# A change to a kernel

A Trainium2 kernel in raw Bass. Each change is traced through the code before it is run; then its result is given, and at the end why.

## The inputs

From the reference program:

~~~python
D_MODEL = 1024
BATCH = 1
SEQ = 1024
DEPTH = 2
P_DIM = 256
N_MIXERS = 2
CONV_WIDTH = 3
M_HEADS = 4
QK_HEAD = D_MODEL // 2 // M_HEADS
V_HEAD = D_MODEL // M_HEADS
QK_DIM = M_HEADS * QK_HEAD
V_DIM = M_HEADS * V_HEAD
MLSTM_IN = 2 * QK_DIM + 2 * V_DIM + 2 * M_HEADS
CHUNK = 64
D_FF = 2816
EPS = 1e-6
N_CONV_LAYERS = (DEPTH + 1) // 2
N_MLSTM_LAYERS = DEPTH // 2
kernel_name = "hybrid_shortconv_mlstm_convglu_sandwich"
_drawn_inputs = setup_inputs
def setup_inputs(seed: int = 0) -> dict:
    key = jax.random.key(seed)
    ks = jax.random.split(key, 24)
    def nrm(k, shape, scale):
        return jax.random.normal(k, shape, jnp.float32) * scale
    def gain(k, shape):
        return 1.0 + 0.05 * jax.random.normal(k, shape, jnp.float32)
    forget_bias = jnp.linspace(3.0, 6.0, M_HEADS, dtype=jnp.float32)
    gate_bias = jnp.concatenate([
        nrm(ks[12], (N_MLSTM_LAYERS, M_HEADS), 0.1),
        forget_bias[None, :] + nrm(ks[13], (N_MLSTM_LAYERS, M_HEADS), 0.1)], axis=-1)
    return {
        "x": nrm(ks[0], (BATCH, SEQ, D_MODEL), 1.0),
        "p": nrm(ks[1], (DEPTH, BATCH, SEQ, P_DIM), 1.0),
        "norm_mix_pre": gain(ks[2], (DEPTH, D_MODEL)),
        "norm_mix_post": gain(ks[3], (DEPTH, D_MODEL)),
        "norm_ffn_pre": gain(ks[4], (DEPTH, D_MODEL)),
        "norm_ffn_post": gain(ks[5], (DEPTH, D_MODEL)),
        "sc_w_in": nrm(ks[6], (N_CONV_LAYERS, D_MODEL, 3 * D_MODEL), D_MODEL ** -0.5),
        "sc_w_conv": nrm(ks[7], (N_CONV_LAYERS, CONV_WIDTH, D_MODEL), CONV_WIDTH ** -0.5),
        "sc_w_out": nrm(ks[8], (N_CONV_LAYERS, D_MODEL, D_MODEL), D_MODEL ** -0.5),
        "ml_w_in": nrm(ks[9], (N_MLSTM_LAYERS, D_MODEL, MLSTM_IN), D_MODEL ** -0.5),
        "ml_gate_bias": gate_bias,
        "ml_head_norm": gain(ks[10], (N_MLSTM_LAYERS, V_DIM)),
        "ml_w_out": nrm(ks[11], (N_MLSTM_LAYERS, V_DIM, D_MODEL), V_DIM ** -0.5),
        "ffn_w_up": nrm(ks[14], (DEPTH, D_MODEL, 2 * D_FF), D_MODEL ** -0.5),
        "ffn_w_conv": nrm(ks[15], (DEPTH, CONV_WIDTH, D_FF), CONV_WIDTH ** -0.5),
        "ffn_w_down": nrm(ks[16], (DEPTH, D_FF, D_MODEL), D_FF ** -0.5),
        "ple_norm_gate": gain(ks[17], (DEPTH, D_MODEL)),
        "ple_w_gate": nrm(ks[18], (DEPTH, D_MODEL, D_MODEL), D_MODEL ** -0.5),
        "ple_w_proj": nrm(ks[19], (DEPTH, P_DIM, D_MODEL), P_DIM ** -0.5),
        "ple_norm_out": gain(ks[20], (DEPTH, D_MODEL)),
    }
def setup_inputs(seed=0):
    import zlib
    import numpy as np
    out = dict(_drawn_inputs(seed))
    spreads = {}
    factors = {'ple_norm_gate': 3.884}
    for name, (base, spread) in spreads.items():
        noise = np.random.default_rng([zlib.crc32(name.encode()), seed]).standard_normal(out[name].shape)
        drawn = base * np.exp(spread * noise) if base else spread * noise
        out[name] = __import__('jax').numpy.asarray(drawn.astype(out[name].dtype))
    for name, factor in factors.items():
        out[name] = (out[name] * factor).astype(out[name].dtype)
    return out
~~~

## The kernel

This version passes the check below. Parts that the changes do not touch are left out, as marked.

~~~python
import concourse.bass as bass
from concourse import mybir
from contextlib import ExitStack
FP32 = mybir.dt.float32
FP32R = mybir.dt.float32r
ALU = mybir.AluOpType
ACT = mybir.ActivationFunctionType
P = 128
D = 1024
SEQ = 1024
DEPTH = 2
PD = 256
# ... lines 13 to 20 left out
DT = D // P
SLOTS = 8
RAWS = 4
# ... lines 24 to 33 left out
        self.groups = []
        self.keys = []
        self.block0 = []
        self.at = {}
        self.used0 = []
        self.z0 = []
        self.blocks = self.used = self.z = 0
    def add(self, key, k):
        self.at[key] = len(self.groups)
# ... lines 43 to 57 left out
def make_plan():
    plan = Plan()
    for layer in range(DEPTH):
        for part in range(2):
# ... lines 62 to 65 left out
        for part in range(PARTS):
# ... lines 67 to 88 left out
    def next(self, name, k=1):
        self.n[name] = self.n.get(name, 0) + k
        return self.sems[name], self.value(name)
# ... lines 92 to 108 left out
def decoder_kernel(nc, x, p, norm_mix_pre, norm_mix_post, norm_ffn_pre, norm_ffn_post, sc_w_in, sc_w_conv,
                   sc_w_out, ml_w_in, ml_gate_bias, ml_head_norm, ml_w_out, ffn_w_up, ffn_w_conv, ffn_w_down,
                   ple_norm_gate, ple_w_gate, ple_w_proj, ple_norm_out, tables, out):
    plan = make_plan()
    ctx = ExitStack()
    with ctx:
        def sb(name, shape, dt=FP32):
            return ctx.enter_context(nc.sbuf_tensor(name, shape, dt))
        S = {name: ctx.enter_context(nc.semaphore(name)) for name in SEMS}
# ... lines 118 to 132 left out
        rs = sb("rs", [P, SEQ])
# ... lines 134 to 142 left out
        core = sb("core", [P, 2562])
        psum = ctx.enter_context(nc.psum_tensor("psum", [P, 8, BLOCKW], FP32))
# ... lines 145 to 176 left out
        c2 = small[:, 4:8]
        c2_pre = small[:, 8:16]
# ... lines 179 to 200 left out
        def half(h):
            return slice(h * HALF, (h + 1) * HALF)
        def x_bank(e):
            return e % 6 if e < 8 else 4 + e % 2
        def block_source(key, k, i=0):
# ... lines 206 to 238 left out
        def stages(e):
            e.start()
            for layer in range(DEPTH):
                kinds = ("c", "u", "b") if layer == 0 else ("qk", "v", "o")
                for part in range(2):
                    mix0, mix1 = (layer, "mix", part, 0), (layer, "mix", part, 1)
                    a, b, o = [(layer, kind, part) for kind in kinds]
                    if layer == 1 and part == 0:
                        e.empty(a, 1)
                        e.gates()
                    else:
                        e.empty(a, 0)
                        e.splits(b)
                        e.empty(a, 1)
                    e.empty(b, 0)
                    if layer == 0:
                        e.splits(o)
# ... lines 256 to 261 left out
                    e.splits(mix0)
                    e.splits(mix1)
                    e.empty(o, 1)
                    if part == 0:
# ... lines 266 to 268 left out
                        e.splits((layer, kinds[0], 1))
# ... lines 270 to 274 left out
                feed_part(e, layer, 1)
                e.loop(LOOPED, lambda: feed_part(e, layer, LOOP0))
                feed_part(e, layer, PARTS - 1)
# ... lines 278 to 289 stand in the diff
            e.empty(gate1, 0)
# ... lines 291 to 296 stand in the diff
            for n, step in enumerate(e.empty_steps(gate1, 1)):
                step()
                e.add_squares()
                if n < 4:
                    e.out_copy(0, 4 + n)
# ... lines 302 to 307 stand in the diff
        def first_blocks(e):
            return {7: range(0, 4), 9: range(4, 6), 11: range(6, 8)}.get(e, ())
        def by_vector(h, b):
            return h == 1 and b in (5, 7)
        def out_copies(h, b):
            done = [by_vector(q // 8, q % 8) for q in range(8 * h + b + 1)]
            return done.count(False), done.count(True)
        def feed_part(e, layer, part):
            ups, (down0, down1) = body_keys(layer, part)[:-2], body_keys(layer, part)[-2:]
            for up, nxt in zip(ups, ups[1:] + [down0]):
                if up != (layer, "up", 0, 0):
                    e.empty(up, 0)
                    e.splits(nxt)
                    if nxt == down0:
                        e.splits(down1)
                    e.empty(up, 1)
            if part < PARTS - 1:
# ... lines 325 to 327 left out
                e.splits((layer, "up", part + 1, 0))
                e.empty(down1, 1)
        def boundary(e, layer, done, key0, key1, post):
            pair = done[1] != "gate"
            proj = key0[1] == "gate"
            work, blocks = {k: [] for k in range(DT)}, {}
            if pair:
                e.empty(done[:3] + (0,), 0)
            e.empty(done, 0)
            e.sums_read(c2)
            e.diagonal(c2)
            if pair:
                first, second = e.empty_steps(done[:3] + (0,), 1), e.empty_steps(done, 1)
                work[0] += first[:1]
                work[1] += first[1:2]
                work[2] += first[2:]
# ... lines 344 to 377 stand in the diff
                    or (key[1] == "down" and key[2] == PARTS - 1))
        class Common:
            def __init__(self, engine, compute):
# ... lines 381 to 388 stand in the diff
                    self.i = i
                    self.c.enter(i)
                    body()
                self.i = 0
                self.c.leave(trips)
            def split(self, key, k):
                pass
            def sums_read(self, factors):
                pass
            def diagonal(self, factors):
# ... lines 399 to 407 stand in the diff
            def add_squares(self):
                pass
            def last_terms(self, h):
                pass
            def out_copy(self, h, b):
                pass
        with nc.Block() as block:
            @block.sync
            def _(sp):
                def load(key, k, i=0):
                    b = plan.block0[plan.at[key]] + k
# ... lines 419 to 421 left out
                    dst = raw[:, b % RAWS, :]
                    if len(src.shape) == 3:
                        dst = dst.rearrange("p (s c) -> p s c", s=2)
                    sp.dma_start(dst, src).then_inc(raw_in[b % RAWS], 16)
                def group(key, i=0):
                    for k in range(plan.groups[plan.at[key]]):
# ... lines 428 to 434 left out
                for w, v in enumerate(NORMS):
# ... lines 436 to 459 left out
                for layer in range(DEPTH):
# ... lines 461 to 469 left out
                    sp.wait_ge(S["bank_free"], 8 * plan.at[(layer, "up", 0, 0)] + 1)
# ... lines 471 to 491 left out
            def _(pe):
                c = Counts(S)
                def bank_free(key, h, t):
                    pe.wait_ge(S["bank_free"], 4 * plan.fill(key, h) + t + 1)
                def gemm(key, h, i=0, ready=None, extra=None, order=None, hold=None):
                    n, fill = plan.at[key], plan.fill(key, h)
                    b0, K = plan.block0[n], plan.groups[n]
                    src_hi, src_lo = (z_hi, z_lo) if key[1] in ("mix", "down", "proj") else (x_hi, x_lo)
                    seen = -1
                    for item in order or [(k, t) for k in range(K) for t in range(4)]:
                        if callable(item):
                            item()
                            continue
                        k, t = item
                        if k > seen:
                            seen = k
                            if extra:
                                extra(k)
                            if h == 0:
                                pe.wait_ge(S["w_lo"], i * PER_PART["w_lo"] + b0 + k + 1)
                            if ready:
                                ready(k)
                        slot = (b0 + k) % SLOTS
                        if k == 0:
                            if fill >= 2:
                                pe.wait_ge(S["bank_free"], i * PER_PART["bank_free"] + 4 * (fill - 2) + t + 1)
                            if hold and t in hold:
                                hold[t]()
                        for step, (w, m) in enumerate(((w_hi, src_hi), (w_hi, src_lo), (w_lo, src_hi))):
                            if key[1] == "v":
                                left, right = m[:, k, h * HALF + t * P:h * HALF + (t + 1) * P], w[:, slot, :]
                            else:
                                left, right = w[:, slot, t * P:(t + 1) * P], m[:, k, half(h)]
                            ins = nc.tensor.matmul(psum[:, 4 * (fill % 2) + t, :], left, right,
                                                   start=(k == 0 and step == 0), stop=(k == K - 1 and step == 2))
                        if k == K - 1:
# ... lines 528 to 538 stand in the diff
                    layer, kind, part, g = key
                    per = 4 if kind == "mix" else 2
                    maker = {("mix", 0): "b", ("mix", 1): "o"}.get((kind, layer))
                    def ready(k):
                        m = plan.at[(layer, maker, part) if maker else (layer, "up", part, k // 2)]
                        pe.wait_ge(S["z_ready"], i * PER_PART["z_ready"] + plan.z0[m] + h * per + k % per + 1)
                    return ready
                def group(key, i=0):
                    for h in range(2):
                        gemm(key, h, i)
                def pair(key, i=0):
                    for h in range(2):
                        gemm(key, h, i, z_ready(key, h, i))
                        gemm(key[:3] + (1,), h, i)
                def norm_sums(h, bank, adds):
                    pe.wait_ge(S["sq_sum"], adds)
                    for j in range(4):
                        ins = nc.tensor.matmul(psum[:, bank, j:j + 1], sq[:, h, j * P:(j + 1) * P], ones[:, 0:1],
                                               start=True, stop=True)
                    ins.then_inc(*c.up("norm_col"))
                def norm_spread(bank):
                    pe.wait_ge(*c.next("norm_diag"))
                    nc.tensor.matmul(psum[:, bank, :], ones[:, :], diag, start=True, stop=True).then_inc(
                        *c.up("norm_row"))
                def rs_read(k):
                    pe.wait_ge(S["rs"], k)
# ... lines 565 to 570 left out
                def turn(nth, done, key0, key1):
                    layer = done[0]
                    first = done[:3] + (0,) if done[1] != "gate" else None
                    proj = key0[1] == "gate"
                    adds, norms = 28 * nth, 2 + 4 * nth
                    def x_ready(h):
                        return lambda k: pe.wait_ge(S["x_ready"], 2 * DT * nth + DT * h + k + 1)
                    def p_read(count):
                        pe.wait_ge(S["p_lo"], 4 * layer + count)
                    def post0(k):
                        if k == (2 if first else 3):
                            bank_free(done, 0, 3)
                            norm_sums(0, 7 if first else 3, adds + (7 if first else 10))
                        if k == (3 if first else 4):
                            norm_spread(7 if first else 3)
                    def post1(k):
                        if first and proj and k == 5:
# ... lines 588 to 600 stand in the diff
                    if first:
                        gemm(first, 0, ready=z_ready(first, 0))
                        gemm(done, 0)
# ... lines 604 to 630 stand in the diff
                        for k in range(DT):
                            for step, (w, m) in enumerate(((zf_hi, x_hi), (zf_hi, x_lo), (zf_lo, x_hi))):
# ... lines 633 to 642 stand in the diff
                    for src, bank in ((rows, 4), (rows2, 6)):
                        for ch in range(CH):
                            ins = nc.tensor.transpose(psum[:, bank + ch // 4, (ch % 4) * P:(ch % 4 + 1) * P],
                                                      src[:, ch * P:(ch + 1) * P], ident[:, :])
                            if ch % 4 == 3:
                                ins.then_inc(*c.up("gate_t"))
                def core_step(part, h):
                    s = 4 * h
                    def step(k):
                        if k == 0:
                            bank_free((1, "v", part), h, 3)
# ... lines 654 to 666 left out
                        if k <= 7:
                            ch, j = 4 * h + k // 2, k % 2
                            cols = slice(ch * P, (ch + 1) * P)
                            head = 2 * part + j
# ... lines 671 to 673 left out
                            for place, row in ((2, head), (3, 32 + head)):
# ... lines 675 to 687 left out
                def behind_core(key, h, step, following=None):
                    order = [(k, 0) for k in range(4)] + [lambda: step(9)] + [(k, t) for k in (0, 1) for t in (1, 2)]
                    rest = [(k, t) for k in range(DT) for t in range(4) if (k, t) not in order]
# ... lines 691 to 712 left out
                def with_x(k):
                    if k == 2:
                        norm_spread(6)
# ... lines 716 to 722 left out
                at = 0
                for j, r in enumerate((P, 66, 66)):
                    ins = nc.tensor.transpose(psum[:, 7, at:at + r], us[0:r, 0, j * P:(j + 1) * P], ident[0:r, 0:r])
                    at += r
# ... lines 727 to 732 left out
                gemm((0, "c", 0), 0, extra=with_x)
                pe.wait_ge(S["xin_ready"], 2 * CH)
                gemm((0, "c", 0), 1, order=late(DT, (2, 3), lambda: norm_spread(7), lambda: rs_read(2)))
                for part in range(2):
                    for kind in ("c", "u", "b")[1 - part:]:
                        group((0, kind, part))
                    if part == 0:
                        pair((0, "mix", part, 0))
                for layer in range(DEPTH):
                    if layer == 1:
                        for part in range(2):
                            if part == 0:
# ... lines 745 to 751 stand in the diff
                            gemm((1, "v", part), 1, extra=step0)
                            step0(8)
                            behind_core((1, "o", part), 0, step0, step1)
                            step1(8)
                            behind_core((1, "o", part), 1, step1)
                            if part == 0:
                                pair((1, "mix", part, 0))
                    turn(3 * layer, (layer, "mix", 1, 1), (layer, "up", 0, 0), (layer, "up", 0, 1))
                    pair((layer, "down", 0, 0))
# ... lines 761 to 765 left out
                    turn(3 * layer + 1, (layer, "down", PARTS - 1, 1), (layer, "gate", 0), (layer, "proj", 0))
                    group((layer, "proj", 1))
# ... lines 768 to 770 left out
                adds = 28 * 5 + 10
                def out_turn(h, r):
                    for tb in range(4):
# ... lines 774 to 777 left out
                        for j in range(4):
                            f = 4 * r + j
                            if tb == 0:
                                pe.wait_ge(S["x_new"], 2 * DT * 5 + DT * h + f + 1)
                            dst = psum[:, bank, j * P:(j + 1) * P]
                            nc.tensor.matmul(dst, x_hi[:, f, cols], ident_r[:, :], start=True, stop=False)
                            nc.tensor.matmul(dst, x_lo[:, f, cols], ident_r[:, :], start=False, stop=False)
                            ins = nc.tensor.matmul(dst, y[:, f, cols], ident[:, :], start=False, stop=True)
# ... lines 786 to 804 left out
            def _(act):
                class Scalar(Common):
                    norms = 0
                    def banks(self, key, h, t):
                        self.eng.wait_ge(S["bank_free"], self.i * PER_PART["bank_free"] + 4 * plan.fill(key, h) + t + 1)
# ... lines 810 to 828 left out
                    def split(self, key, k):
# ... lines 830 to 832 left out
                        if old >= 0:
                            m = max(g for g in range(len(plan.groups)) if plan.block0[g] <= old)
                            kk = old - plan.block0[m]
                            if plan.groups[m] == SLOTS and kk < SLOTS - 1:
                                self.eng.wait_ge(S["block_used"], self.i * PER_PART["block_used"] + plan.used0[m] + kk + 1)
                            else:
                                self.eng.wait_ge(S["acc"], self.i * PER_PART["acc"] + 4 * plan.fill(plan.keys[m], 1) + 4)
# ... lines 840 to 843 left out
                    def row(self, dst):
# ... lines 845 to 847 left out
                        nc.scalar.activation(dst, psum[:, bank, :], ACT.Copy).then_inc(*self.c.up("rs"))
                    def sums_read(self, factors):
                        n = self.c.n.get("norm_col", 0)
                        act.wait_ge(*self.c.next("norm_col"))
                        nc.scalar.activation(c1[:, n % 2, :], psum[:, NORM_BANKS[2 + n], 0:4], ACT.Copy).then_inc(
                            *self.c.up("norm_c1"))
                    def factors_read(self, dst):
                        self.row(dst)
                    def square(self, src, h, t):
                        dst = sq[:, h, :]
                        if t > 0:
                            n = self.c.n.get("sq_sum", 0)
                            dst = sqt[n % 3]
# ... lines 861 to 863 left out
                        self.nc.activation(dst, src, ACT.Square).then_inc(*self.c.up("sq_tmp"))
                    def z_part(self, zt, h, b):
                        self.eng.wait_ge(*self.c.next("act_prod"))
                        self.nc.activation(z_hi[:, zt, half(h)], us[:, b, :], ACT.Copy).then_inc(*self.c.up("z_hi"))
                    def empty_steps(self, key, h):
                        def branch(t):
                            self.banks(key, h, t)
                            self.square(y[:, 4 * key[3] + t, half(h)], h, 4 * key[3] + t)
                        def gated(t):
                            if t < 4:
                                self.banks(key, h, t)
                                nc.scalar.activation(v_tmp[:, t % 2, :], v_tmp[:, t % 2, :], ACT.Sigmoid).then_inc(
                                    *self.c.up("sig"))
                            if t > 0:
                                act.wait_ge(*self.c.next("gated"))
                                self.square(y[:, 3 + t, half(h)], h, 3 + t)
                        if key[1] == "gate":
                            return [lambda t=t: gated(t) for t in range(5)]
                        return [lambda t=t: branch(t) for t in range(4)]
                    def empty(self, key, h, between=None):
# ... lines 884 to 893 left out
                        elif kind == "gate":
                            for t in range(4):
                                self.banks(key, h, t)
                                nc.scalar.activation(y[:, t, half(h)], y[:, t, half(h)], ACT.Sigmoid).then_inc(
# ... lines 898 to 917 left out
                    def renew(self, layer, which, h, work, key, blocks):
                        for k in range(DT):
# ... lines 920 to 922 left out
                            nc.scalar.activation(x_hi[:, k, half(h)], xn[:, k % 2, :], ACT.Copy).then_inc(
# ... lines 924 to 933 left out
                    def p_split(self, h):
                        for f in range(2):
                            act.wait_ge(*self.c.next("p_t"))
                            nc.scalar.activation(z_hi[:, f, half(h)], psum[:, 4 + f, :], ACT.Copy).then_inc(
                                *self.c.up("p_hi"))
                    def gates(self):
                        act.wait_ge(S["gate_step"], GATE_ABS)
                        a = y[0:4, 3, :]
                        nc.scalar.activation(a, a, ACT.Exp, scale=-1.0).then_inc(*self.c.up("gate_e"))
                        act.wait_ge(*self.c.now("gate_e"))
                        nc.scalar.activation(a, a, ACT.Ln, bias=1.0).then_inc(*self.c.up("gate_e"))
                        act.wait_ge(S["gate_step"], GATE_ROWS_DONE)
                        for dst, src, scale in ((rows[32:36, :], y[0:4, 1, :], 1.0), (rows[64:68, :], y[0:4, 2, :], 1.0),
                                                (rows2[32:36, :], y[0:4, 5, :], -1.0)):
                            nc.scalar.activation(dst, src, ACT.Exp, scale=scale).then_inc(*self.c.up("gate_e"))
# ... lines 949 to 975 left out
            def _(dve):
                class Vector(Common):
                    squared = []
                    def acc(self, key, h, t):
                        self.eng.wait_ge(S["acc"], self.i * PER_PART["acc"] + 4 * plan.fill(key, h) + t + 1)
                        return psum[:, 4 * (plan.fill(key, h) % 2) + t, :]
# ... lines 982 to 985 left out
                    def start(self):
                        for e in range(2 * CH):
# ... lines 988 to 999 left out
                                                    ALU.subtract).then_inc(*self.c.up("xin_ready"))
                            for k in first_blocks(e):
                                self.split((0, "c", 0), k)
# ... lines 1003 to 1011 stand in the diff
                                                factors.unsqueeze(2).to_broadcast([P, 4, P]),
                                                ALU.mult).then_inc(*self.c.up("norm_diag"))
# ... lines 1014 to 1020 stand in the diff
                        self.eng.wait_ge(*self.c.next("w_hi"))
                        g = gain_of(key, k)
                        w, hi = raw[:, b % RAWS, :], w_hi[:, b % SLOTS, :].bitcast(FP32)
# ... lines 1024 to 1040 left out
                    def empty_steps(self, key, h):
                        c, v = self.c, nc.vector
                        def branch(t):
                            bank = self.acc(key, h, t)
                            tile = y[:, 4 * key[3] + t, half(h)]
                            dve.wait_ge(*c.now("bank_free", 3))
                            v.tensor_tensor(tile, bank, tile, ALU.add).then_inc(*c.up("bank_free"))
                            self.squared.append((h, 4 * key[3] + t))
                        def gated(t):
                            if t < 4:
                                bank = self.acc(key, h, t)
                                dve.wait_ge(*c.now("gated"))
                                v.tensor_tensor(v_tmp[:, t % 2, :], bank, rs[:, half(h)], ALU.mult).then_inc(
                                    *c.up("bank_free"))
                            if t > 0:
                                tile = y[:, 3 + t, half(h)]
                                dve.wait_ge(*c.next("sig"))
                                v.tensor_tensor(tile, v_tmp[:, (t - 1) % 2, :], tile, ALU.mult).then_inc(
                                    *c.up("gated"))
                                self.squared.append((h, 3 + t))
                        if key[1] == "gate":
                            return [lambda t=t: gated(t) for t in range(5)]
                        return [lambda t=t: branch(t) for t in range(4)]
                    def empty(self, key, h, between=None):
                        self.drain(key, h, between)
                        if between and key[1] != "up":
                            between()
                    def drain(self, key, h, between):
# ... lines 1069 to 1076 left out
                        elif kind in ("mix", "down"):
                            for t in range(4):
                                bank = self.acc(key, h, t)
                                tile = y[:, 4 * key[3] + t, half(h)]
                                if key[2] == 0:
                                    w.tensor_copy(tile, bank).then_inc(*c.up("bank_free"))
                                else:
                                    wait(*c.now("bank_free", 3))
                                    w.tensor_tensor(tile, bank, tile, ALU.add).then_inc(*c.up("bank_free"))
                        elif kind == "proj":
                            for t in range(4):
                                bank = self.acc(key, h, t)
                                tile = y[:, 4 * key[2] + t, half(h)]
                                if key[2] == 0:
                                    wait(*c.next("sig"))
                                    w.tensor_tensor(tile, bank, tile, ALU.mult).then_inc(*c.up("bank_free"))
                                    self.add_squares()
                                    self.squared.append((h, t))
                                else:
                                    w.tensor_copy(tile, bank).then_inc(*c.up("bank_free"))
                            self.add_squares()
                        elif kind == "gate":
                            wait(*c.now("x_t"))
                            for t in range(4):
                                bank = self.acc(key, h, t)
                                w.tensor_tensor(y[:, t, half(h)], bank, rsh, ALU.mult).then_inc(*c.up("bank_free"))
                        elif kind == "c":
                            wait(*c.now("act_prod"))
                            for t in range(4):
                                bank = self.acc(key, h, t)
                                w.tensor_tensor(conv_out[:, t, half(h)], bank, rsh, ALU.mult).then_inc(
                                    *c.up("bank_free"))
                        elif kind == "u":
                            for t in range(4):
# ... lines 1111 to 1117 left out
                                w.tensor_tensor(cu[:, 2:2 + HALF], bank, rsh, ALU.mult).then_inc(*c.up("bank_free"))
                                wait(*c.now("bank_free"))
# ... lines 1120 to 1129 left out
                        elif kind == "b":
                            wait(*c.now("cu"))
                            for t in range(5):
                                if t < 4:
# ... lines 1134 to 1138 left out
                                    w.tensor_tensor(us[:, t % 2, :], bank, rsh, ALU.mult).then_inc(*c.up("bank_free"))
                                if t >= 1:
                                    wait(*c.now("bank_free", 1 if t < 4 else 0))
                                    w.tensor_tensor(us[:, (t - 1) % 2, :], us[:, (t - 1) % 2, :],
                                                    conv_out[:, t - 1, half(h)], ALU.mult).then_inc(*c.up("act_prod"))
                                    c.skip("z_ready")
                        elif kind == "up":
# ... lines 1146 to 1158 left out
                            for j in range(2):
                                bank = self.acc(key, h, 2 + j)
                                w.tensor_tensor(us[:, j, :], bank, rsh, ALU.mult).then_inc(*c.up("bank_free"))
                            if between:
                                between()
                            wait(*c.now("bank_free", 2))
# ... lines 1165 to 1178 left out
                        elif kind == "qk":
                            wait(*c.now("act_prod"))
                            for t in range(4):
                                bank = self.acc(key, h, t)
                                w.scalar_tensor_tensor(big[:, t, half(h)], bank, 1.0 if t < 2 else QKH ** -0.5, rsh,
                                                       ALU.mult, ALU.mult).then_inc(*c.up("bank_free"))
                        elif kind == "v":
                            wait(*c.now("c_upd"))
                            wait(*c.now("core_sw"))
                            for t in range(4):
                                bank = self.acc(key, h, t)
                                w.tensor_scalar(v_sb[:, 4 * h + t, :, 0:VH], bank.rearrange("p (j e) -> p j e", j=2),
                                                c2_pre[:, 4 * h + t:4 * h + t + 1], ONES, ALU.mult,
                                                ALU.mult).then_inc(*c.up("bank_free"))
                        elif kind == "o":
                            if h == 0:
                                wait(*c.now("core_h"))
                            for t0 in (0, 2):
                                wait(*c.now("z_ready"))
                                for t in (t0, t0 + 1):
                                    bank = self.acc(key, h, t)
                                    w.tensor_tensor(us[:, t % 2, :], bank, rsh, ALU.mult).then_inc(*c.up("bank_free"))
                                for t in (t0, t0 + 1):
                                    wait(*c.next("sig"))
                                    w.scalar_tensor_tensor(us[:, t % 2, :], us[:, t % 2, :], 1.0,
                                                           big[:, t // 2 + 2 * (t % 2), half(h)], ALU.add,
                                                           ALU.mult).then_inc(*c.up("act_prod"))
                                    c.skip("z_ready")
                    def renew(self, layer, which, h, work, key, blocks):
                        c = self.c
                        for k in range(DT):
                            g = norm_col(which, layer, k)
                            dve.wait_ge(*c.now("x_ready", 1 if k else 0))
                            dve.wait_ge(*c.now("sq_tmp"))
                            nc.vector.scalar_tensor_tensor(xn[:, k % 2, :], y[:, k, half(h)], gains[:, g:g + 1],
# ... lines 1214 to 1219 left out
                            self.squared.append((h, k))
                            c.skip("x_ready")
                            for other in work[k]:
                                other()
                            for b in blocks.get(k, ()):
                                self.split(key, b)
                        self.add_squares()
                    def last_terms(self, h):
                        for k in range(DT):
                            g = norm_col(5, 1, k)
                            tile = y[:, k, half(h)]
# ... lines 1231 to 1236 left out
                                                  psum[:, b, :]).then_inc(*self.c.up("out_d"))
                    def p_split(self, h):
                        for f in range(2):
                            dve.wait_ge(*self.c.next("p_hi"))
# ... lines 1241 to 1247 stand in the diff
                        v.tensor_tensor(gate_g, gate_raw, gains[:, g0:g0 + DT].unsqueeze(2).to_broadcast([P, DT, 8]),
                                        ALU.mult).then_inc(*c.up("gate_step"))
                        v.memset(zf_hi.bitcast(FP32), 0.0).then_inc(*c.up("gate_step"))
# ... lines 1251 to 1253 left out
                            v.tensor_copy(zf_hi[:, :, to:to + 4], gate_g[:, :, of:of + 4]).then_inc(*c.up("gate_step"))
                        dve.wait_ge(*c.now("gate_step"))
                        for to, of in ((0, 0), (64, 4)):
# ... lines 1257 to 1262 stand in the diff
                        v.memset(chunk_on, 1.0).then_inc(*c.up("gate_step"))
                        v.memset(v_sb[:, :, :, VH:VH + 1], 1.0).then_inc(*c.up("gate_step"))
                        dve.wait_ge(*c.now("gate_step"))
                        v.memset(chunk_on.rearrange("p (c n) -> p c n", n=P)[:, :, 0:1], 0.0).then_inc(
                            *c.up("gate_step"))
                        for h in range(2):
                            dve.wait_ge(*c.next("gate_acc"))
                            for q, r in ((0, 0), (1, 64)):
                                v.tensor_tensor(y[r:r + 4, q, half(h)], psum[r:r + 4, h, :], rs[r:r + 4, half(h)],
                                                ALU.mult).then_inc(*c.up("gate_ev"))
                        dve.wait_ge(*c.now("gate_ev"))
# ... lines 1274 to 1313 left out
                    def core(self, part, h, nxt):
# ... lines 1315 to 1319 left out
                        for k in range(10):
                            if 1 <= k <= 8:
                                u = k - 1
                                ch, j = 4 * h + u // 2, u % 2
                                head = 2 * part + j
# ... lines 1325 to 1335 left out
                            if k <= 7:
                                ch, j = 4 * h + k // 2, k % 2
                                head = 2 * part + j
# ... lines 1339 to 1359 left out
            def _(pool):
                class Pool(Common):
# ... lines 1362 to 1368 left out
                    def factors(self, dst, sums, eps, name):
# ... lines 1370 to 1372 left out
                        nc.gpsimd.tensor_tensor(dst, pow_in[:, 0:n], minus_half[:, 0:n], ALU.pow).then_inc(
                            *self.c.up(name))
                    def sums_read(self, factors):
                        n = self.c.n.get("norm_c1", 0)
                        pool.wait_ge(*self.c.next("norm_c1"))
                        self.factors(factors, c1[:, n % 2, :], D * EPS * ONES, "norm_c2")
                    def empty(self, key, h, between=None):
# ... lines 1380 to 1382 left out
                        for t in range(n):
                            zt = 2 * key[3] + t if key[1] == "up" else t
                            self.eng.wait_ge(*self.c.next("z_hi"))
                            self.nc.tensor_tensor(z_lo[:, zt, half(h)], us[:, t % 2, :],
                                                  z_hi[:, zt, half(h)].bitcast(FP32), ALU.subtract).then_inc(
                                *self.c.up("z_ready"))
                    def renew(self, layer, which, h, work, key, blocks):
                        c = self.c
                        for k in range(DT + 1):
                            if k < DT:
                                pool.wait_ge(*c.now("x_ready"))
                                nc.gpsimd.tensor_tensor(x_old[:, k % 2, :], x_hi[:, k, half(h)].bitcast(FP32),
                                                        x_lo[:, k, half(h)].bitcast(FP32), ALU.add).then_inc(
                                    *c.up("x_old"))
                            if k > 0:
                                pool.wait_ge(*c.next("x_hi"))
                                nc.gpsimd.tensor_tensor(x_lo[:, k - 1, half(h)], xn[:, (k - 1) % 2, :],
                                                        x_hi[:, k - 1, half(h)].bitcast(FP32), ALU.subtract).then_inc(
# ... lines 1401 to 1412 left out
def kernel(**inputs):
# ... lines 1414 to 1418 left out
    for name in _INS:
        a = np.ascontiguousarray(inputs[name])
        arrays[f"in_{name}"] = a
        args.append(nc.dram_tensor(f"in_{name}", a.shape, mybir.dt.from_np(a.dtype), kind="ExternalInput").ap())
# ... lines 1423 to 1426 left out
    args.append(nc.dram_tensor("in_tables", tables.shape, FP32, kind="ExternalInput").ap())
# ... lines 1428 to 1430 left out
~~~

## The check

Each version is built for the chip and then run in the instruction-level simulator with its race detector on. The run must end, and the outputs must be finite and agree with the reference within bounds. A version can fail by a data race, a semaphore race, a deadlock, NaN or inf, wrong values, a read of memory that it has not written, or a refusal by the build. The simulator fills memory that was never written with NaN and refuses most reads of bytes that still belong to an earlier tile. The race detector takes semaphore waits and drains, with what follows from them, as order. Queue order serves between TensorE's matmuls and transposes, except in the row-tile case below; on another engine it does not order a compute instruction's write after an earlier compute instruction's read, whatever the distance. It also counts as data races, when nothing orders them, two engines on one PSUM bank and 32-partition quadrant, reads included; two matmuls from different row tiles of one tiling mode into one bank and quadrant; and two Pool instructions in which different Q7 cores both read or both write the same 16 partitions, the cores being counted from each operand's start partition. A wait on an engine's compute instruction covers its earlier compute instructions. Most reads of SBUF or PSUM bytes last written under another tensor's name are refused, padding included.

## Change 1, to the kernel above

~~~diff
--- before.py
+++ after.py
@@ -278,12 +278,14 @@
                 gate0, proj0, proj1, gate1 = [(layer, kind, g) for kind, g in
                                               (("gate", 0), ("proj", 0), ("proj", 1), ("gate", 1))]
                 boundary(e, layer, (layer, "down", PARTS - 1, 1), gate0, proj0, 3)
+                e.splits(proj1)
                 e.empty(gate0, 1)
                 e.empty(proj0, 0)
-                e.splits(proj1)
+                e.splits(gate1, range(0, 4))
                 e.empty(proj0, 1)
+                e.splits(gate1, range(4, 6))
                 e.empty(proj1, 0)
-                e.splits(gate1)
+                e.splits(gate1, range(6, 8))
                 e.empty(proj1, 1)
                 if layer + 1 < DEPTH:
                     boundary(e, layer, gate1, (1, "qk", 0), (1, "v", 0), 5)
@@ -291,6 +293,7 @@
             e.sums_read(c2)
             e.diagonal(c2)
             e.factors_read(rs_post[0])
+            e.factors_stand()
             e.last_terms(0)
             for b in range(4):
                 e.out_copy(0, b)
@@ -302,6 +305,7 @@
             e.sums_read(c2)
             e.diagonal(c2)
             e.factors_read(rs_post[1])
+            e.factors_stand()
             e.last_terms(1)
             for b in range(8):
                 e.out_copy(1, b)
@@ -344,34 +348,38 @@
                 work[4] += second[:2]
                 work[5] += second[2:]
                 blocks |= {1: [0], 2: [1], 3: [2, 3], 4: [4], 5: [5], 6: [6], 7: [7]}
-                work[6].append(lambda: e.sums_read(c2))
-                if proj:
-                    work[5].append(lambda: e.p_split(0))
-                    work[6].append(lambda: e.p_split(1))
-                work[7].append(lambda: e.diagonal(c2))
             else:
+                e.gate_weights()
                 e.split(key0, 0)
                 e.split(key0, 1)
                 blocks |= {k: [k + 2] for k in range(DT - 2)}
-                for n, step in enumerate(e.empty_steps(done, 1)):
-                    work[3 + n].append(step)
+                steps = e.empty_steps(done, 1)
+                work[3] += steps[:2]
+                work[4] += steps[2:4]
+                work[5] += steps[4:]
+            work[6].append(lambda: e.sums_read(c2))
+            if proj:
+                work[5].append(lambda: e.p_split(0))
+                work[6].append(lambda: e.p_split(1))
+            work[7].append(lambda: e.diagonal(c2))
             e.factors_read(rs_post[0])
+            e.factors_stand()
             e.renew(layer, post, 0, work, key0, blocks)
-            if not pair:
-                e.sums_read(c2)
-                e.diagonal(c2)
             e.factors_read(rs_post[1])
+            e.factors_stand()
             work = {k: [] for k in range(DT)}
             work[0].append(lambda: e.sums_read(c2_pre[:, 0:4]))
-            work[1].append(lambda: e.diagonal(c2_pre[:, 0:4]))
-            work[2].append(lambda: e.factors_read(rs[:, half(0)]))
+            work[2].append(lambda: e.diagonal(c2_pre[:, 0:4]))
+            work[3].append(lambda: e.factors_read(rs[:, half(0)]))
             e.renew(layer, post, 1, work, key1, {6: [0], 7: [1]})
+            e.factors_stand()
             def pre1():
                 for k in range(2, plan.groups[plan.at[key1]]):
                     e.split(key1, k)
                 e.sums_read(c2_pre[:, 4:8])
                 e.diagonal(c2_pre[:, 4:8])
                 e.factors_read(rs[:, half(1)])
+                e.factors_stand()
             e.empty(key0, 0, pre1)
         def last_branch(key):
             return (key[1:] in (("gate", 1), ("proj", 0)) or (key[1] == "mix" and key[2] == 1)
@@ -381,8 +389,8 @@
                 self.eng, self.nc = engine, compute
                 self.c = Counts(S)
                 self.i = 0
-            def splits(self, key):
-                for k in range(plan.groups[plan.at[key]]):
+            def splits(self, key, blocks=None):
+                for k in blocks or range(plan.groups[plan.at[key]]):
                     self.split(key, k)
             def loop(self, trips, body):
                 with self.eng.Fori(0, trips) as i:
@@ -399,9 +407,13 @@
                 pass
             def factors_read(self, dst):
                 pass
+            def factors_stand(self):
+                pass
             def empty_steps(self, key, h):
                 return []
             def p_split(self, h):
+                pass
+            def gate_weights(self):
                 pass
             def gates(self):
                 pass
@@ -528,11 +540,11 @@
                             ins.then_inc(S["acc"], 1)
                         elif h == 1 and t == 3 and K == SLOTS:
                             ins.then_inc(S["block_used"], 1)
-                def late(K, ts, between, after):
+                def late(K, ts, between, after, head=3):
                     early = [t for t in range(4) if t not in ts]
-                    first = min(K, 3)
-                    order = [(k, t) for k in range(min(K, 2)) for t in early] + [between]
-                    order += [(k, t) for k in range(2, first) for t in early] + [after]
+                    first = min(K, head)
+                    order = [(k, t) for k in range(min(K, head - 1)) for t in early] + [between]
+                    order += [(k, t) for k in range(head - 1, first) for t in early] + [after]
                     order += [(k, t) for k in range(first) for t in ts]
                     return order + [(k, t) for k in range(first, K) for t in range(4)]
                 def z_ready(key, h, i=0):
@@ -588,13 +600,13 @@
                             pe.wait_ge(p_in, 16 * (layer + 1))
                             bank_free(done, 1, 1)
                             p_transpose(0)
-                        if first and k == 6:
+                        if k == 6:
                             bank_free(done, 1, 3)
                             norm_sums(1, 6, adds + 19)
                             if proj:
                                 p_read(2)
                                 p_transpose(1)
-                        if first and k == 7:
+                        if k == 7:
                             norm_spread(6)
                     def post0_read():
                         rs_read(norms + 1)
@@ -604,27 +616,19 @@
                         gemm(first, 1, ready=z_ready(first, 1), extra=post0)
                         gemm(done, 1, order=[(k, t) for k in range(4) for t in range(3)] + [(k, 3) for k in range(4)],
                              hold={3: post0_read})
-                        gemm(key0, 0, ready=x_ready(0), extra=post1)
                     else:
                         gemm(done, 0)
                         gemm(done, 1, extra=post0)
-                        gemm(key0, 0, ready=x_ready(0), hold={3: post0_read})
-                        bank_free(done, 1, 3)
-                        norm_sums(1, 6, adds + 21)
+                    gemm(key0, 0, ready=x_ready(0), extra=post1, hold=None if first else {3: post0_read})
                     norm_sums(0, 7, adds + 21)
-                    if not first:
-                        norm_spread(6)
                     gemm(key0, 1, ready=x_ready(1), hold={0: lambda: p_read(3), 1: lambda: p_read(4)} if proj else None,
-                         order=late(DT, (2, 3), lambda: norm_spread(7), lambda: rs_read(norms + 3)))
+                         order=late(DT, (2, 3), lambda: norm_spread(7), lambda: rs_read(norms + 3), head=4))
                     bank_free(key0, 0, 3)
                     norm_sums(1, 3, adds + 28)
                     if key0[1] != "qk":
                         gemm(key1, 0, order=late(plan.groups[plan.at[key1]], (3,), lambda: norm_spread(3),
                                                  lambda: rs_read(norms + 4)))
                         gemm(key1, 1)
-                    else:
-                        norm_spread(3)
-                        rs_read(norms + 4)
                 def gates_pe():
                     pe.wait_ge(*c.next("gate_w"))
                     for h in range(2):
@@ -633,10 +637,15 @@
                                 ins = nc.tensor.matmul(psum[0:68, h, :], w[:, k, :], m[:, k, half(h)],
                                                        start=(k == 0 and step == 0), stop=(k == DT - 1 and step == 2))
                         ins.then_inc(*c.up("gate_acc"))
-                    pe.wait_ge(*c.next("gate_ev", 4))
-                def gate_columns(k):
-                    if k != DT - 2:
-                        return
+                        if h == 0:
+                            norm_spread(3)
+                    rest = [(k, t) for k in range(DT) for t in (0, 1)]
+                    evicted = c.next("gate_ev", 4)
+                    gemm((1, "v", 0), 0, order=[(k, 2) for k in range(DT)] + [(k, 3) for k in range(DT)]
+                         + rest[:10] + [gate_columns] + rest[10:],
+                         hold={0: lambda: pe.wait_ge(*evicted),
+                               3: lambda: rs_read(2 + 4 * 3)})
+                def gate_columns():
                     bank_free((1, "qk", 0), 1, 3)
                     pe.wait_ge(S["gate_step"], GATE_ROWS_DONE)
                     pe.wait_ge(S["gate_e"], GATE_EXPS)
@@ -745,7 +754,7 @@
                                 gates_pe()
                             else:
                                 group((1, "qk", 1))
-                            gemm((1, "v", part), 0, extra=gate_columns if part == 0 else None)
+                                gemm((1, "v", part), 0)
                             if part == 0:
                                 pe.wait_ge(S["gate_step"], GATE_COLUMNS_DONE)
                             step0, step1 = core_step(part, 0), core_step(part, 1)
@@ -1003,9 +1012,9 @@
                             if e == 7:
                                 self.diagonal(c2_pre[:, 0:4])
                         nc.vector.tensor_copy(ident_r[:, :], ident[:, :]).then_inc(*self.c.up("const_r"))
-                        self.factors_read(None)
+                        self.factors_stand()
                         self.diagonal(c2_pre[:, 4:8])
-                        self.factors_read(None)
+                        self.factors_stand()
                     def spread(self, factors):
                         nc.vector.tensor_tensor(diag.rearrange("p (j n) -> p j n", j=4),
                                                 ident[:, :].unsqueeze(1).to_broadcast([P, 4, P]),
@@ -1014,7 +1023,7 @@
                     def diagonal(self, factors):
                         dve.wait_ge(*self.c.next("norm_c2"))
                         self.spread(factors)
-                    def factors_read(self, dst):
+                    def factors_stand(self):
                         dve.wait_ge(*self.c.next("rs"))
                     def split(self, key, k):
                         b = plan.block0[plan.at[key]] + k
@@ -1241,7 +1250,7 @@
                             nc.vector.tensor_tensor(z_lo[:, f, half(h)], psum[:, 4 + f, :],
                                                     z_hi[:, f, half(h)].bitcast(FP32), ALU.subtract).then_inc(
                                 *self.c.up("p_lo"))
-                    def gates(self):
+                    def gate_weights(self):
                         c, v = self.c, nc.vector
                         g0 = norm_col(0, 1)
                         dve.wait_ge(gate_w_in, 16 * 3)
@@ -1257,6 +1266,8 @@
                             ins = v.tensor_tensor(zf_lo[:, :, to:to + 4], gate_g[:, :, of:of + 4],
                                                   zf_hi[:, :, to:to + 4].bitcast(FP32), ALU.subtract)
                         ins.then_inc(*c.up("gate_w"))
+                    def gates(self):
+                        c, v = self.c, nc.vector
                         chunk_on = y[0:4, 4, :]
                         v.memset(rows, 0.0).then_inc(*c.up("gate_step"))
                         v.memset(rows2, 0.0).then_inc(*c.up("gate_step"))
~~~

### Trace

1. Hunks in order.
- Tail of `stages`: `splits(proj1)` moves ahead of `empty(gate0, 1)`, and the gate1 splits are cut into 0-3, 4-5 and 6-7.
- Out turns: `factors_stand` is added twice.
- `boundary`: the non-pair branch gets `gate_weights`, regrouped steps, and the norm work inside `renew`. The diagonal moves to work[2] and the row read to work[3].
- `Common`: `splits(key, blocks)` and two stubs.
- PE `late`: gains `head`. `post1` now runs for non-pair turns too, with `adds + 19` on bank 6.
- `turn`: one `gemm(key0, 0)` call, and the qk tail is dropped.
- `gates_pe`: takes `norm_spread(3)` and the whole (1,"v",0) h=0 gemm with a custom order. `gate_columns` becomes an order item.
- Vector: `factors_read` becomes `factors_stand` on "rs", and `gates` is split in two.

2. Can the moved splits deadlock? Number the gate0 blocks 0-7, proj0 8-9, proj1 10-11, gate1 12-19. proj1 overwrites the slots of gate0 blocks 2 and 3, so Scalar waits `block_used` from gate0 h=1, t=3. That gemm needs the banks of `done` h=1, which were emptied in `renew`. gate1 blocks 0-3 replace gate0 4-7. Blocks 4-5 replace proj0 and wait acc of proj0 h=1, whose banks need gate0 h=1 emptied, which is already done. Blocks 6-7 wait acc of proj1 h=1, which needs proj0 h=1 emptied, also done. The split order still matches the plan, and `range(0, 4)` is truthy, so `blocks or` picks it.

3. Do the "rs" counts match, and is `diag` protected? Per boundary Scalar makes four rows: rs_post[0], rs_post[1], rs half 0 and rs half 1. Vector stands four times: before renew 0, before renew 1, after renew 1, and in `pre1`. Each `diagonal` has a stand between it and the previous one, so PE's read of `diag` precedes each rewrite. rs half 0 is first used in `empty(key0, 0, ...)`, after the third stand. Balanced.

4. Does PE meet the new `head=4`? The order is k=0,1,2 with t=0,1, then `norm_spread(7)`, then k=3, then `rs_read(norms + 3)`. The spread needs the diagonal of work[2], issued after Vector's k=2 item. Scalar waits for the row at k=3, after its x_hi for k=2. Pool's third iteration gives x_ready for k=2 without that row. For proj0, K=2 with the default head yields the former list.

5. Is `adds + 19` right for the non-pair turn? proj0 gives 3+3 adds and gate1 h=0 gives 4, hence `adds + 10`. gate1 h=1 adds 4 more by work[5] (`gated(4)`), and renew tiles k=1..5 add 5: 10+4+5 = 19, with k=6 following. tile y[7] of h=1 is squared in work[5], so it is included. Bank 6 is free through `bank_free(done, 1, 3)`. At most three squares fall in one k (k=4: renew, gated 2, gated 3), as in the pair branch. The flush lines are left out.

6. `gate_weights` moved earlier: `dve.wait_ge(gate_w_in, 16 * 3)` now precedes the qk splits. The lines that issue those DMAs and that define `zf_hi`, `gate_raw` and `gate_g` are left out, so neither a stall nor an overlap can be shown. The gate_step order is unchanged.

7. `gates_pe`: gate sums go to banks 0 and 1, after `bank_free(key0, 0, 3)` for qk h=0. `norm_spread(3)` waits Vector's diagonal in `pre1`, which needs only the earlier `norm_sums(1, 3, ...)`. The turn has nth=2, so norms=10, and the last row is 14 = `2 + 4 * 3`. Hold 3 is correct. Hold 0 waits four `gate_ev` before bank 0, and bank 1 follows it.

8. Which `acc` values does the custom order produce? The order is all (k,2), then all (k,3), then `rest` with (k,0),(k,1). In `gemm`, `if k == K - 1: ins.then_inc(S["acc"], 1)` increments once as each t finishes. With f = fill of (1,"v",0) h=0:
- (7,2) brings acc to 4f+1.
- (7,3) brings it to 4f+2.
- (7,0) brings it to 4f+3.
- (7,1) brings it to 4f+4.

The reader is `self.eng.wait_ge(S["acc"], ... + 4 * plan.fill(key, h) + t + 1)`, followed by `psum[:, 4 * (plan.fill(key, h) % 2) + t, :]`. For t=0 it waits 4f+1, which is met when bank 2 is complete. For t=1 it waits 4f+2, met when bank 3 is complete. Banks 0 and 1 may be unfinished.

9. Do other orders in the passing code ever finish out of t order? `late` with K=8 ends k=7 as t=0..3. With K=2 and ts=(3,), (1,0),(1,1),(1,2) come before (1,3). The mix/down order puts (3,0),(3,1),(3,2) before (3,3). `behind_core` leaves its k=7 entries in the sorted `rest`. Only the new list breaks the convention.

10. Does anything else hold Vector until (7,0)? Vector runs `gates`, then `empty(b, 0)`. Gates may wait for `gate_t` from `gate_columns`, placed after `rest[:10]`, meaning (0,0) through (4,1). The entries (5,0) to (7,1), 18 matmuls, follow it on the queue. A wait on a transpose covers earlier PE work, not those later matmuls. The v drain's other waits are `c.now("c_upd")` and `c.now("core_sw")`, where nothing from part 0's core has been produced. PE signals only acc between `gate_columns` and the end of this gemm. So Vector's read of bank 0 has no order with PE's writes of k=5..7 into bank 0, and likewise for bank 1. The Trainium skill's PSUM page makes a TensorE write and a VectorE read in one bank and quadrant a collision unless semaphores keep them apart.

11. Could this be seen as a semaphore race? All acc increments come from PE in queue order, so each value has one definite incrementer. The semaphore is sound but stands for the wrong bank. Partial sums would also give wrong values in v, yet the detector meets the unordered accesses first.

12. Weighing: the acc order in (1,"v",0) h=0 leaves two bank reads unordered on every schedule. The hidden sources of step 6 are only possible trouble. The forecast is a data race on PSUM banks 0 and 1 between the v matmuls and Vector's scaling into `v_sb`.

Verdict before the run: it fails with a data race (chance of passing: 4 in 100).

### Result

The version failed with a data race.

~~~text
PsumBankConflict: PSUM bank conflict (core 0): DVE READ(psum) and the earlier PE WRITE(psum) both use PSUM bank 0, partitions 0-31, and nothing orders them: the earlier instruction is PE instruction #5666 and engine DVE is only synchronized with PE instructions through #5663.
Prior Instruction I-6360 :  PE Matmult out=[dt.float32@psum_set:[[4096, 128], [1, 512]]] in=[dt.float32r@w_lo_set+2560:[[4096, 128], [1, 512]], dt.float32r@x_hi_set+5120:[[8192, 128], [1, 128]]] start_tensor_calc=False stop_tensor_calc=False tile_size=(128, 128) tile_position=(0, 0) 
Current Instruction I-16589 : DVE TensorScalarPtr wait:S[acc]>=305 out=[dt.float32@area_set:[[4112, 128], [257, 2], [1, 256]]] in=[dt.float32@psum_set:[[4096, 128], [1, 512]], dt.float32@small_set+8:[[312, 128], [1, 1]], 1024] op0=AluOpType.mult reverse0=False op1=AluOpType.mult reverse1=False apply_transpose=False is_tensor_scalar_addr=False is_scalar_tensor_tensor=False is_tensor_tensor_scan=False negate_second_output=False  update:S[bank_free]++1
~~~

## Trying a fix

Step 8 found it. `S[acc]>=305` is 4·76 + 1, met by (7,2); PE #5666 is (5,0) in bank 0, its offset 5120 giving k=5. PE must finish t=0 to 3 in order: (7,2) and (7,3) belong after (7,1).

~~~diff
--- before.py
+++ after.py
@@ -642,6 +642,6 @@
                     rest = [(k, t) for k in range(DT) for t in (0, 1)]
                     evicted = c.next("gate_ev", 4)
-                    gemm((1, "v", 0), 0, order=[(k, 2) for k in range(DT)] + [(k, 3) for k in range(DT)]
-                         + rest[:10] + [gate_columns] + rest[10:],
+                    gemm((1, "v", 0), 0, order=[(k, 2) for k in range(DT - 1)] + [(k, 3) for k in range(DT - 1)]
+                         + rest[:10] + [gate_columns] + rest[10:] + [(DT - 1, 2), (DT - 1, 3)],
                          hold={0: lambda: pe.wait_ge(*evicted),
                                3: lambda: rs_read(2 + 4 * 3)})
~~~

The last block now finishes as t=0, 1, 2, 3, so each `acc` count names a complete bank. All 32 pairs still occur once, and `seen` takes the `w_lo` wait for k=7 at (7,0). Both holds and `gate_columns` keep their places, so no new cycle of waits appears. The remaining risk is a fault in the core or in layer 1 that the failed run had not reached; that is modest, since the later turns repeat layer 0's code. Chance of passing: 85 in 100.

The patched version passed the check.

The run confirms that finishing the banks in t order closes the fault; the patched version was not run on a chip. It is a cure and adds no wait. Only the last block of banks 2 and 3 gives up its early place. Having Vector's v drain wait for the fill's fourth count would also serve. The forecast's "the later turns repeat layer 0's code" covers `turn`, but neither `core_step` nor `out_turn`.

## Why change 1 failed

The rule comes from the code: `gemm` adds one to `acc` when any t reaches `k == K - 1`, while the reader takes the nth count of a fill to mean bank t=n-1. Before the change the call passed no order, and the default k-major list kept the two in step. A chip can be harmed: by the Trainium skill's PSUM page a TensorE write and a VectorE read at the same time in one bank and quadrant collide, and the read may take unfinished sums.

The trace in hindsight. Step 8 decided it, and step 10 closed it by showing that nothing else held Vector back. Recounted and sound: fills and slots in step 2, 10+4+5 = 19 in step 5, row 14 in step 7. Step 4 has one slip that changes nothing: Pool writes `x_lo[:, k - 1, ...]`, so `x_ready` for k=2 comes in its iteration k=3, the fourth, which needs Scalar's `x_hi` for k=2 and still not the row. Step 7's "needs only" is also too narrow: in `pre1` Scalar makes the splits of (1,"v",0) before its `sums_read`, and they wait for `block_used` and `acc` of the qk h=1 gemm. That gemm stands ahead of `norm_spread(3)` in PE's queue, so this adds no cycle. Step 6 rests on left-out lines. So does part of step 9, on `behind_core`, and of step 10, on the waits inside `gates`. The patched version keeps the change's splits, stands, `head=4` and `gate_weights`, so the simulator does not object to them together; this says nothing about the chip.

To carry over. When a matmul order is rearranged and one counting semaphore tells the reader which bank is done, list the order in which each bank's last matmul finishes and compare it with the count that the reader waits for per bank.
